# A change to a kernel

A Trainium2 kernel in raw Bass. Each change is traced through the code before it is run; then its result is given, and at the end why.

## The inputs

From the reference program:

~~~python
D_MODEL = 1024
BATCH = 1
SEQ = 2048
DEPTH = 1
HEAD_DIM = 64
MIX_WIDTH = D_MODEL
RWKV_WIDTH = MIX_WIDTH // 2
ATTN_WIDTH = MIX_WIDTH - RWKV_WIDTH
RWKV_HEADS = RWKV_WIDTH // HEAD_DIM
ATTN_Q_HEADS = ATTN_WIDTH // HEAD_DIM
ATTN_KV_HEADS = 2
ATTN_GROUP = ATTN_Q_HEADS // ATTN_KV_HEADS
DECAY_LORA = 64
ICLR_LORA = 64
GATE_LORA = 128
N_DIRS = 2
WINDOW = 128
BLOCK = 128
REL_BUCKETS = 32
REL_MAX_DIST = 128
D_FF = ((8 * D_MODEL // 3 + 127) // 128) * 128
CONV_WIDTH = 3
NORM_EPS = 1e-6
LNX_EPS = 64e-5
RWKV_SPLITS = [RWKV_WIDTH, 2 * RWKV_WIDTH, 3 * RWKV_WIDTH,
               3 * RWKV_WIDTH + DECAY_LORA, 3 * RWKV_WIDTH + DECAY_LORA + ICLR_LORA]
RWKV_COLS = 3 * RWKV_WIDTH + DECAY_LORA + ICLR_LORA + GATE_LORA
KV_COLS = ATTN_KV_HEADS * HEAD_DIM
ATTN_COLS = ATTN_WIDTH + 2 * KV_COLS
N_IN = RWKV_COLS + ATTN_COLS
kernel_name = "hybrid_rwkv7_swa_convglu_encoder"
_drawn_inputs = setup_inputs
def setup_inputs(seed: int = 0) -> dict:
    key = jax.random.key(seed)
    ks = jax.random.split(key, 26)
    L, C = DEPTH, RWKV_WIDTH
    nrm = lambda k, shape, s: jax.random.normal(k, shape, jnp.float32) * s
    return {
        "x": nrm(ks[0], (BATCH, SEQ, D_MODEL), 1.0),
        "g_mix": 1.0 + nrm(ks[1], (L, D_MODEL), 0.02),
        "w_in": nrm(ks[2], (L, D_MODEL, N_IN), D_MODEL ** -0.5),
        "mu_prev": jax.random.uniform(ks[3], (L, RWKV_COLS), jnp.float32, 0.0, 0.5),
        "mu_next": jax.random.uniform(ks[4], (L, RWKV_COLS), jnp.float32, 0.0, 0.5),
        "w0": jax.random.uniform(ks[5], (L, N_DIRS, C), jnp.float32, -6.5, -1.0),
        "w2": nrm(ks[6], (L, N_DIRS, DECAY_LORA, C), 0.1),
        "a0": nrm(ks[7], (L, N_DIRS, C), 0.3),
        "a2": nrm(ks[8], (L, N_DIRS, ICLR_LORA, C), 0.5 * ICLR_LORA ** -0.5),
        "g2": nrm(ks[9], (L, GATE_LORA, C), GATE_LORA ** -0.5),
        "k_k": 0.85 + nrm(ks[10], (L, C), 0.05),
        "k_a": 1.0 + nrm(ks[11], (L, C), 0.05),
        "r_k": nrm(ks[12], (L, RWKV_HEADS, HEAD_DIM), 0.1),
        "lnx_w": 1.0 + nrm(ks[13], (L, C), 0.02),
        "lnx_b": nrm(ks[14], (L, C), 0.01),
        "q_gain": 1.0 + nrm(ks[15], (L, HEAD_DIM), 0.02),
        "k_gain": 1.0 + nrm(ks[16], (L, HEAD_DIM), 0.02),
        "rel_bias": nrm(ks[17], (REL_BUCKETS, ATTN_Q_HEADS), 0.3),
        "sink": nrm(ks[18], (L, ATTN_Q_HEADS), 0.5),
        "w_out": nrm(ks[19], (L, MIX_WIDTH, D_MODEL), MIX_WIDTH ** -0.5),
        "g_ffn": 1.0 + nrm(ks[20], (L, D_MODEL), 0.02),
        "w_up": nrm(ks[21], (L, D_MODEL, 2 * D_FF), D_MODEL ** -0.5),
        "conv_w": nrm(ks[22], (L, CONV_WIDTH, 2 * D_FF), CONV_WIDTH ** -0.5),
        "conv_b": nrm(ks[23], (L, 2 * D_FF), 0.01),
        "w_down": nrm(ks[24], (L, D_FF, D_MODEL), D_FF ** -0.5),
    }
def setup_inputs(seed=0):
    import zlib
    import numpy as np
    out = dict(_drawn_inputs(seed))
    spreads = {}
    factors = {'g_mix': 3.504,
     'w2': 4.276,
     'lnx_w': 28.062,
     'lnx_b': 60.821,
     'q_gain': 8.0,
     'k_gain': 8.0,
     'rel_bias': 7.87,
     'sink': 8.0,
     'g_ffn': 12.647,
     'conv_b': 24.917}
    for name, (base, spread) in spreads.items():
        noise = np.random.default_rng([zlib.crc32(name.encode()), seed]).standard_normal(out[name].shape)
        drawn = base * np.exp(spread * noise) if base else spread * noise
        out[name] = __import__('jax').numpy.asarray(drawn.astype(out[name].dtype))
    for name, factor in factors.items():
        out[name] = (out[name] * factor).astype(out[name].dtype)
    return out
~~~

## The kernel

This version passes the check below. Parts that the changes do not touch are left out, as marked.

~~~python
from contextlib import ExitStack
import numpy as np
import concourse.bass as bass
from concourse import mybir
ALU = mybir.AluOpType
ACT = mybir.ActivationFunctionType
AX_X = mybir.AxisListType.X
F32 = mybir.dt.float32
F32R = mybir.dt.float32r
P = 128
T = 2048
DM = 1024
KD = DM // P
NT = 512
TN = T // NT
# ... lines 16 to 19 left out
AH = 8
L = 64
NCH = T // L
NB = T // P
FT = 22
# ... lines 25 to 31 left out
    at, out = 0, {}
# ... lines 33 to 58 left out
def semaphores(nc, ctx, phase, names):
    return {n: ctx.enter_context(nc.semaphore(f"{phase}_{n}")) for n in names}
# ... lines 61 to 63 left out
def product(pe, out, w_hi, w_lo, x_hi, x_lo, start, stop):
    pe.matmul(out, w_hi, x_hi, start=start, stop=False)
    pe.matmul(out, w_hi, x_lo, start=False, stop=False)
    return pe.matmul(out, w_lo, x_hi, start=False, stop=stop)
def part_product(pe, out, w_hi, w_lo, x_hi, x_lo, start, stop):
    pe.matmul(out, w_hi, x_hi, start=start, stop=False, skip_group_check=True)
    pe.matmul(out, w_hi, x_lo, start=False, stop=False, skip_group_check=True)
    return pe.matmul(out, w_lo, x_hi, start=False, stop=stop, skip_group_check=True)
# ... lines 72 to 79 left out
    half = AH // 2
# ... lines 81 to 84 left out
def first_block(nc, K):
    QK = AH // 2 + 1
    MT = QK + 1
# ... lines 88 to 92 left out
        sb = lambda n, s, t=F32: ctx.enter_context(nc.sbuf_tensor("first_" + n, s, t))
        ps = lambda n, s: ctx.enter_context(nc.psum_tensor("first_" + n, s, F32))
        S = semaphores(nc, ctx, "first", [
            "const_in", "rb_in", "ones_set", "bias_row", "bias_copied", "bias_out", "gained"]
            + [f"x_in{k}" for k in range(KD)] + ["q_saved0", "q_saved1", "q_in", "bias_in"]
            + ["x_squared", "x_summed", "x_rooted", "x_inverted", "scaled", "high", "low",
               "w_in0", "w_in1", "w_hi", "w_lo", "projected", "copied", "squared", "summed", "rooted", "inverted", "normed",
               "turned", "v_copied"])
        xt = sb("xt", [P, KD, NT])
# ... lines 102 to 104 left out
        w_hi = sb("w_hi", [P, 2, KD, P], F32R)
        w_lo = sb("w_lo", [P, 2, KD, P], F32R)
# ... lines 107 to 118 left out
        onehot, outside, row = early[0:32, 0:512], early[0:1, 512:1024], early[0:AH, 1024:1536]
        toks = lambda n: slice(n * NT, (n + 1) * NT)
        is_qk = lambda g: g >= 0 and g % MT < QK
        qk_count = lambda g: g // MT * QK + min(g % MT, QK)
        def done(eng, name, n):
            if n > 0:
                eng.wait_ge(S[name], n)
# ... lines 126 to 235 left out
                def split(g):
                    done(act, f"w_in{g % 2}", 16 * (g // 2 + 1))
                    done(act, "projected", g - 1)
                    nc.scalar.copy(w_hi[:, g % 2], w[:, g % 2]).then_inc(S["w_hi"], 1)
# ... lines 240 to 271 left out
                def body(g, n, m):
                    if g + 1 < ITEMS:
                        split(g + 1)
                    if g >= 1:
                        head_root(g - 1) if is_qk(g - 1) else copy_v(g - 1)
                    if n + 1 < TN:
                        if m in (1, 2):
                            squares(n + 1, range(4 * (m - 1), 4 * m))
                        elif m >= 4:
                            high(n + 1, HIGH[m])
                    take(g)
                    if n + 1 < TN and m == 2:
                        root(n + 1)
# ... lines 285 to 293 left out
                def split(g):
                    done(pool, "w_hi", g + 1)
                    tt(w_lo[:, g % 2], w[:, g % 2], w_hi[:, g % 2].bitcast(F32), ALU.subtract).then_inc(
                        S["w_lo"], 1)
                split(0)
                scale(0, range(KD))
                def body(g, n, m):
                    if g + 1 < ITEMS:
                        split(g + 1)
                    if n + 1 < TN and m >= 3:
                        scale(n + 1, SCALE[m])
# ... lines 305 to 310 left out
                def low(n, ks):
                    for k in ks:
                        done(dve, "high", n * KD + k + 1)
                        nc.vector.scalar_tensor_tensor(
                            out=K.h_lo[:, k, toks(n)], in0=xt[:, k], scalar=K.vec("g_mix", k),
                            in1=K.h_hi[:, k, toks(n)].bitcast(F32), op0=ALU.mult,
                            op1=ALU.subtract).then_inc(S["low"], 1)
# ... lines 318 to 336 left out
                def body(g, n, m):
                    if n + 1 < TN and m == 3:
                        invert(n + 1)
                    if n + 1 < TN and m >= 4:
                        low(n + 1, HIGH[m])
                    if g >= 1 and is_qk(g - 1):
                        normed(g - 1)
# ... lines 344 to 348 left out
def attention_block(nc, K):
    HH = AH // 2
    HW = HH // 2
# ... lines 352 to 357 left out
        sb = lambda n, s: ctx.enter_context(nc.sbuf_tensor("attention_" + n, s, F32))
        ps = lambda n, s: ctx.enter_context(nc.psum_tensor("attention_" + n, s, F32))
        S = semaphores(nc, ctx, "attention", [
            "q_in0", "q_in1", "w_in", "w_hi", "w_lo", "sink_set", "end_sink", "scored", "biased", "exped", "inverted",
            "scaled_pool", "scaled_dve", "turned", "copied_even", "copied_odd", "weighed", "out_copied",
            "out_saved0", "out_saved1"])
# ... lines 364 to 381 left out
        def done(eng, name, n):
            if n > 0:
                eng.wait_ge(S[name], n)
# ... lines 385 to 479 left out
                def copy(i, b, h):
                    if i % 2 == 0:
                        copy_turned(act, nc.scalar.copy, i, b, "copied_even")
# ... lines 483 to 488 left out
                def split(i, b, h):
                    if i == ITEMS - 1:
                        done(act, "w_in", 16)
                        nc.scalar.copy(K.rwkv_hi[:, :, :], K.rwkv_w[:, :, :]).then_inc(S["w_hi"], 1)
# ... lines 493 to 525 left out
                def copy(i, b, h):
                    if i % 2:
                        copy_turned(dve, nc.vector.tensor_copy, i, b, "copied_odd")
# ... lines 529 to 531 left out
                def split(i, b, h):
                    if i == ITEMS - 1:
                        done(dve, "w_hi", 1)
                        nc.vector.tensor_tensor(K.rwkv_lo[:, :, :], K.rwkv_w[:, :, :], K.rwkv_hi[:, :, :].bitcast(F32),
                                                ALU.subtract).then_inc(S["w_lo"], 1)
# ... lines 537 to 541 left out
        sb = lambda n, s, t=F32: ctx.enter_context(nc.sbuf_tensor("rwkv_project_" + n, s, t))
        S = semaphores(nc, ctx, "rwkv_project", ["padded", "keep_a", "keep_set", "w_in", "w_hi", "w_lo"]
                       + [f"{n}{b}" for b in range(2)
                          for n in ("projected", "copied", "mixed0", "mixed1", "mixed2", "stored")]
                       + ["lora_copied", "lora_in", "w0_in"])
        w_hi = [K.rwkv_hi, sb("w_hi1", [P, KD, P], F32R)]
        w_lo = [K.rwkv_lo, sb("w_lo1", [P, KD, P], F32R)]
# ... lines 549 to 556 left out
        store = K.rkv.rearrange("c p m t -> p m c t")
# ... lines 558 to 564 left out
                sp.sem_inc(S["w_in"], 16)
# ... lines 566 to 607 left out
                def split(m, b):
                    act.wait_ge(S["w_in"], m * 16 + 16)
                    nc.scalar.copy(w_hi[b][:, :, :], w[:, :, :]).then_inc(S["w_hi"], 1)
                act.sem_inc(S["w_hi"], 1)
# ... lines 612 to 634 left out
                def split(m, b):
                    dve.wait_ge(S["w_hi"], m + 1)
                    nc.vector.tensor_tensor(w_lo[b][:, :, :], w[:, :, :], w_hi[b][:, :, :].bitcast(F32),
                                            ALU.subtract).then_inc(S["w_lo"], 1)
                dve.sem_inc(S["w_lo"], 1)
# ... lines 640 to 672 left out
GATE = {n: slice(RU * j, RU * j + RU) for j, n in enumerate(GATES)}
# ... lines 674 to 683 left out
        sb = lambda n, s: ctx.enter_context(nc.sbuf_tensor("gates_" + n, s, F32))
        ps = lambda n, s: ctx.enter_context(nc.psum_tensor("gates_" + n, s, F32))
        S = semaphores(nc, ctx, "gates", [
            "tok_lora", "iclr_lora", "ss", "csum", "sig", "iclr", "sq", "log", "inv", "row", "kk", "b1",
            "ones", "less", "csum_out", "keep", "kd", "kn", "w_in", "k_in0", "k_in1", "saved0", "saved1"])
        lora = K.lora
        tri = sb("tri", [P, 2, P])
        row = sb("row", [P, T])
# ... lines 692 to 706 left out
        def done(eng, name, n):
            if n > 0:
                eng.wait_ge(S[name], n)
# ... lines 710 to 848 left out
                    nc.vector.tensor_copy(row[0:64, at], K.xw[0:64, at]).then_inc(S["row"], 1)
# ... lines 850 to 885 left out
def recurrence_block(nc, K):
    LAG = 8
    RING = LAG + 1
    GROUP = 4
    NG = NCH // GROUP
    BL = 32
    PARTS = (0.31, 0.62, 0.93, 1.0)
    SLOTS = range(-LAG - 1, NCH)
# ... lines 894 to 897 left out
        def sb(n, *s):
            return [ctx.enter_context(nc.sbuf_tensor(f"rec_{n}{d}", [P, *s], F32)) for d in range(2)]
        def one(n, *s):
            return ctx.enter_context(nc.sbuf_tensor("rec_" + n, [P, *s], F32))
        S = {}
# ... lines 903 to 921 left out
        toks = sb("toks", RU, 2, L)
# ... lines 923 to 930 left out
        low = sb("low", RU, L)
# ... lines 932 to 940 left out
        bank = [[ctx.enter_context(nc.psum_tensor(f"rec_bank{j}{d}", [P, RU, P], F32)) for j in range(4)]
                for d in range(2)]
# ... lines 943 to 953 left out
        def done(eng, name, d, n):
            if n > 0:
                eng.wait_ge(S[name][d], n)
# ... lines 957 to 1011 left out
                def store(c):
                    for d in DIRS:
                        done(sp, "y_copied", d, c + 1)
                        sp.dma_start(K.y_dirs[d, at_chunk(c, d)],
                                     ys[d][:, c % 2].rearrange("p m t -> p (m t)")).then_inc(
                            S[parity("y", c)][d], 16)
# ... lines 1018 to 1357 left out
def mix_block(nc, K):
    CN = NT // L
    EARLY = 6
    LATE = 2
    SLOTS = TN * KD
    with ExitStack() as ctx:
        sb = lambda n, s, t=F32: ctx.enter_context(nc.sbuf_tensor("mix_" + n, s, t))
        ps = lambda n, s: ctx.enter_context(nc.psum_tensor("mix_" + n, s, F32))
        S = semaphores(nc, ctx, "mix", [
            "g2_in", "w_in0", "w_in1", "w_hi", "w_lo", "y_in", "k_in", "v_in", "a_in", "x_in0", "x_in1", "x_in2",
            "saved0", "saved1", "saved2", "both", "key0", "mean", "centred", "squared", "key1",
            "square_mean", "dot", "gate", "log", "inv", "norm0", "bonus", "with_bonus", "gated", "hi", "lo",
            "used", "summed", "added", "x_squared", "gathered", "total", "total_root", "total_inv",
            "x0_in", "x1_in", "h", "h_hi", "h_lo", "up_w_in", "up_w_hi", "up_w_lo", "ahead"])
        sb("below", [P, K.consts.shape[1]])
        w_hi = sb("w_hi", [P, KD, KD, P], F32R)
        w_lo = sb("w_lo", [P, KD, KD, P], F32R)
        hi = sb("hi", [P, KD, NT], F32R)
        lo = sb("lo", [P, KD, NT], F32R)
        xt = sb("x", [P, 3, NT])
        x_sq = sb("x_sq", [P, 2, NT])
        total = sb("total", [P, NT])
# ... lines 1380 to 1390 left out
        ORDER = list(range(RU, KD)) + list(range(RU))
        slots = range(-EARLY - 1, SLOTS)
        first = lambda n: -EARLY if n == 0 else (n - 1) * KD + LATE
        item_at = {first(n) + u: (n * RU + u, n, u) for n in range(TN) for u in range(RU)}
        toks = lambda n: slice(n * NT, (n + 1) * NT)
# ... lines 1396 to 1405 left out
        def done(eng, name, n):
            if n > 0:
                eng.wait_ge(S[name], n)
# ... lines 1409 to 1413 left out
        with nc.Block() as block:
            @block.sync
            def _(sp):
# ... lines 1417 to 1430 left out
                def load_keys(n, at, rkv, gat):
                    done(sp, "dot", n * RU)
                    for d in range(2):
                        cols = GATE[f"kd_{d}"]
# ... lines 1435 to 1445 left out
                def load_next(n):
                    x2 = K.x2_dram.rearrange("m p t -> p m t")
# ... lines 1448 to 1478 left out
            def _(pe):
# ... lines 1480 to 1525 left out
                def up_ahead(i, to):
                    done(pe, "up_w_lo", i)
                    done(pe, "h_lo", i * HALF)
                    a_hi, a_lo, b_hi, b_lo = up_operand(K, i)
# ... lines 1530 to 1540 left out
            def _(act):
# ... lines 1542 to 1598 left out
            def _(pool):
# ... lines 1600 to 1620 left out
            def _(dve):
# ... lines 1622 to 1626 left out
                def low(n):
                    for i, k in enumerate(ORDER):
                        done(dve, "hi", n * KD + i + 1)
                        if k >= RU:
                            op = tt(lo[:, k], attn[:, k - RU], hi[:, k].bitcast(F32), ALU.subtract)
                        else:
                            op = tt(by_chunk(lo[:, k]), y[:, 0, :, k], by_chunk(hi[:, k].bitcast(F32)),
                                    ALU.subtract)
                        op.then_inc(S["lo"], 1)
# ... lines 1636 to 1700 left out
def up_block(nc, K):
    G = 2 * FT
    HALF = KD // 2
    with ExitStack() as ctx:
        S = semaphores(nc, ctx, "up", [f"p{i}" for i in UP_PARTS] + [f"a_hi{i}" for i in UP_PARTS]
                       + [f"a_lo{i}" for i in UP_PARTS] + [f"b_hi{i}" for i in UP_PARTS]
                       + [f"b_lo{i}" for i in UP_PARTS]
                       + ["a11_in", "a12_in", "a21_in", "a22_in", "s1_sum", "s2_sum", "s3_sum", "s4_sum",
                          "t1_sum", "t2_sum", "t3_sum", "t4_sum", "s1", "u2", "u4", "c11", "c12", "c21", "c22",
                          "tap0_g", "tap1_g", "tap2_g", "tap0_v", "tap1_v", "tap2_v", "sig", "gated", "out",
# ... lines 1711 to 1715 left out
        bank = lambda i: K.up_p[:, i]
# ... lines 1717 to 1719 left out
        count = lambda g: 2 * NT + 1 if second(g) else 2 * NT - 1
        here = lambda g: 1 if second(g) else 2
        cols = lambda g, shift=0: slice(here(g) + shift, here(g) + shift + count(g))
# ... lines 1723 to 1727 left out
        def done(eng, name, n):
            if n > 0:
                eng.wait_ge(S[name], n)
# ... lines 1731 to 1737 left out
        with nc.Block() as block:
            @block.sync
            def _(sp):
# ... lines 1741 to 1754 left out
                def load_second():
                    x2 = K.x2_dram.rearrange("m p t -> p m t")
# ... lines 1757 to 1764 left out
                def store(g):
                    done(sp, "out", g + 1)
                    first = 2 * NT - 1 if second(g) else 0
                    sp.dma_start(K.act_out[g % FT][:, first:first + count(g)], con[:, 1, 0:count(g)]).then_inc(
                        S["saved"], 16)
# ... lines 1770 to 1783 left out
            def _(pe):
                def part(i, g, to, start):
                    n = second(g)
                    done(pe, f"a_lo{i}", g if i <= 2 else g + 1)
                    a_hi, a_lo, b_hi, b_lo = up_operand(K, i)
# ... lines 1789 to 1813 left out
            def _(act):
                copy = nc.scalar.copy
# ... lines 1816 to 1830 left out
                def part_high(i, n):
                    parts_free(act, i, n)
                    for c in range(2):
                        if i in (6, 7):
                            done(act, {6: "t2_sum", 7: "t3_sum"}[i], 2 * n + c + 1)
                            of = K.b_sum[i][:, chunk(c)]
                        elif i in (1, 2):
                            done(act, "h", 16)
                            of = stage[:, 2 * (i - 1), chunk(c)]
                        elif i == 3:
                            done(act, "h", 16 * n)
                            of = stage[:, 3, chunk(c)]
                        elif i == 5:
                            done(act, "t1_sum", 2 * n + c + 1)
                            of = stage[:, 1, chunk(c)]
                        else:
                            done(act, "t4_sum", 2 * n + c + 1)
                            of = stage[:, 0, chunk(c)]
                        copy(K.b_hi[i][:, chunk(c)], of).then_inc(S[f"b_hi{i}"], 1)
                def s1(g):
                    done(act, "p1", g)
                    done(act, "c11", g)
                    copy(s1_sb[:, :], bank(UP_X[g % 2])).then_inc(S["s1"], 1)
                def u2(g):
                    done(act, "p6", g + 1)
                    done(act, "c21", g)
                    copy(u2_sb[:, :], bank(UP_X[g % 2])).then_inc(S["u2"], 1)
                def u4(g):
                    done(act, "p5", g + 1)
                    done(act, "c22", g)
                    copy(u4_sb[:, :], bank(UP_X[g % 2])).then_inc(S["u4"], 1)
                def c12(g):
                    done(act, "p3", g + 1)
                    done(act, "gated", g)
                    done(act, "kept", g)
                    copy(raw[:, 0, T1], bank(UP_X[g % 2])).then_inc(S["c12"], 1)
                def tap0(half, g):
# ... lines 1868 to 1878 left out
                    nc.scalar.activation(con[:, half, 0:count(g)], raw[:, half, cols(g)], ACT.Identity,
                                         scale=cw(1, half, g), bias=cb(half, g)).then_inc(S[f"tap0_{c}"], 1)
                def sigmoid(g):
                    done(act, "tap2_g", g + 1)
                    done(act, "kept", g + 1)
                    nc.scalar.activation(raw[:, 0, cols(g)], con[:, 0, 0:count(g)], ACT.Sigmoid).then_inc(S["sig"], 1)
# ... lines 1885 to 1928 left out
            def _(pool):
                nc.gpsimd.memset(raw[:, :, 1:2 + 2 * NT + 1:2 * NT + 1], 0.0).then_inc(S["padded"], 1)
                for g in range(G):
                    if second(g):
                        done(pool, "gated", g)
                        done(pool, "tap2_v", g)
                        nc.gpsimd.tensor_copy(raw[:, :, 0:2], halo[:, g % FT]).then_inc(S["kept"], 1)
                    else:
                        done(pool, "c12", g + 1)
                        done(pool, "c22", g + 1)
                        nc.gpsimd.tensor_copy(halo[:, g % FT], raw[:, :, 2 * NT:2 * NT + 2]).then_inc(S["kept"], 1)
            @block.vector
            def _(dve):
                tt = nc.vector.tensor_tensor
                stt = nc.vector.scalar_tensor_tensor
                add, sub = ALU.add, ALU.subtract
                def s3_sum(g):
# ... lines 1946 to 1948 left out
                    tt(K.a_sum[7][:, :, :], A["11"], A["21"], sub).then_inc(S["s3_sum"], 1)
                def s2_sum(g):
# ... lines 1951 to 1953 left out
                    tt(K.a_sum[6][:, :, :], A["22"], K.a_sum[7][:, :, :], sub).then_inc(S["s2_sum"], 1)
                def s4_sum(g):
                    done(dve, "a_lo2", g)
                    done(dve, "s2_sum", g + 1)
                    tt(A["12"], A["12"], K.a_sum[6][:, :, :], sub).then_inc(S["s4_sum"], 1)
                def s1_sum(g):
                    done(dve, "p5", g)
                    tt(K.a_sum[5][:, :, :], A["21"], A["22"], add).then_inc(S["s1_sum"], 1)
                def low(i, g, of):
                    done(dve, f"a_hi{i}", g if i <= 2 else g + 1)
                    if i == 6:
                        done(dve, "s4_sum", g + 1)
                    if i == 7:
                        done(dve, "s2_sum", g + 1)
                    tt(K.a_lo[i][:, :, :], of, f32(K.a_hi[i][:, :, :]), sub).then_inc(S[f"a_lo{i}"], 1)
                def summed_low(i, g):
                    low(i, g, K.a_sum[i][:, :, :])
                def t3_sum(n, c):
                    parts_free(dve, 7, n)
                    done(dve, "h", 16 * n)
                    tt(K.b_sum[7][:, chunk(c)], stage[:, 3, chunk(c)], stage[:, 1, chunk(c)], sub).then_inc(
                        S["t3_sum"], 1)
                def t2_sum(n, c):
                    parts_free(dve, 6, n)
                    done(dve, "t3_sum", 2 * n + c + 1)
                    tt(K.b_sum[6][:, chunk(c)], K.b_sum[7][:, chunk(c)], stage[:, 0, chunk(c)], add).then_inc(
                        S["t2_sum"], 1)
                def t1_sum(n, c):
                    tt(stage[:, 1, chunk(c)], stage[:, 1, chunk(c)], stage[:, 0, chunk(c)], sub).then_inc(
                        S["t1_sum"], 1)
                def t4_sum(n, c):
                    done(dve, "t2_sum", 2 * n + c + 1)
                    done(dve, "t1_sum", 2 * n + c + 1)
                    done(dve, "b_lo1", 2 * n)
                    tt(stage[:, 0, chunk(c)], stage[:, 2, chunk(c)], K.b_sum[6][:, chunk(c)], sub).then_inc(
                        S["t4_sum"], 1)
                def part_low(i, n, c):
# ... lines 1991 to 1995 left out
                    of = (K.b_sum[i][:, chunk(c)] if i >= 6 else
                          stage[:, {1: 0, 2: 2, 3: 3, 4: 0, 5: 1}[i], chunk(c)])
                    tt(K.b_lo[i][:, chunk(c)], of, f32(K.b_hi[i][:, chunk(c)]), sub).then_inc(S[f"b_lo{i}"], 1)
# ... lines 1999 to 2005 left out
                def c11(g):
                    done(dve, "p2", g)
                    done(dve, "s1", g + 1)
                    done(dve, "gated", g)
                    tt(raw[:, 0, T0], bank(UP_Z), s1_sb[:, :], add).then_inc(S["c11"], 1)
                def c22(g):
                    done(dve, "p7", g + 1)
                    done(dve, "u4", g + 1)
                    done(dve, "kept", g)
                    tt(raw[:, 1, T1], bank(UP_Y[g % 2]), u4_sb[:, :], add).then_inc(S["c22"], 1)
                def c21(g):
                    done(dve, "p4", g + 1)
                    done(dve, "u2", g + 1)
                    tt(raw[:, 1, T0], bank(UP_Y[g % 2]), u2_sb[:, :], add).then_inc(S["c21"], 1)
                def taps(half, g):
                    c = "gv"[half]
                    to = con[:, half, 0:count(g)]
                    done(dve, f"tap0_{c}", g + 1)
                    stt(out=to, in0=raw[:, half, cols(g, -1)], scalar=cw(0, half, g), in1=to, op0=ALU.mult,
                        op1=ALU.add).then_inc(S[f"tap1_{c}"], 1)
                    done(dve, f"tap1_{c}", g + 1)
                    stt(out=to, in0=raw[:, half, cols(g, 1)], scalar=cw(2, half, g), in1=to, op0=ALU.mult,
                        op1=ALU.add).then_inc(S[f"tap2_{c}"], 1)
                def gated(g):
                    done(dve, "sig", g + 1)
                    to = con[:, 0, 0:count(g)]
                    tt(to, to, raw[:, 0, cols(g)], ALU.mult).then_inc(S["gated"], 1)
                def out(g):
                    done(dve, "gated", g + 1)
                    done(dve, "tap2_v", g + 1)
                    tt(con[:, 1, 0:count(g)], con[:, 0, 0:count(g)], con[:, 1, 0:count(g)], ALU.mult).then_inc(
# ... lines 2037 to 2043 left out
                def second_parts(n):
                    for c in range(2):
                        t1_sum(n, c)
                        t4_sum(n, c)
                        part_low(6, n, c)
                for g in range(-1, G + 1):
                    switch = g == LAST
                    now, ahead = live(g), live(g + 1)
                    if live(g - 1):
                        c21(g - 1)
                    if now:
                        low(4, g, A["22"])
# ... lines 2056 to 2058 left out
                    if ahead:
                        s3_sum(g + 1)
                    if live(g - 1):
                        taps(1, g - 1)
                    if ahead:
                        s2_sum(g + 1)
# ... lines 2065 to 2067 left out
                    if now:
                        c11(g)
# ... lines 2070 to 2073 left out
                    if ahead and g >= 0:
                        low(2, g + 1, A["12"])
                    if now:
                        c22(g)
                    if ahead:
                        s4_sum(g + 1)
                        summed_low(6, g + 1)
                        s1_sum(g + 1)
                        summed_low(5, g + 1)
                    if g == -1 or switch:
                        second_parts(second(g + 1))
                    if switch:
                        for c in range(2):
                            part_low(2, 1, c)
                    if g == -1 or switch:
                        for c in range(2):
                            part_low(5, second(g + 1), c)
                    if live(g + 2):
                        low(1, g + 2, A["11"])
                    if 3 <= g < 3 + 2 * KD:
                        scaled(g - 3)
                    if now:
                        taps(0, g)
                    if ahead:
                        low(3, g + 1, A["12"])
                    if g == -1 or switch:
                        for i in (3, 4):
                            for c in range(2):
# ... lines 2102 to 2214 stand in the diff
            conv_w=3 * 2 * FT, conv_b=2 * FT)
def build(nc, d, out):
    K = Kit()
    K.nc = nc
    K.d = d
    K.out = out
    cat, ncst = columns_at(CONST_COLS)
    vat, nvec = columns_at(VECS)
    K.vec_at = vat
    K.bias_rows = nc.dram_tensor("bias_rows", [AH, BIAS_COPIES, 512], F32, kind=d["_scratch"]).ap()
    K.rkv = nc.dram_tensor("rkv_chunks", [NCH, P, 3 * RU, L], F32, kind=d["_scratch"]).ap()
    K.gates = nc.dram_tensor("gate_chunks", [NCH, P, len(GATES) * RU, L], F32, kind=d["_scratch"]).ap()
    K.q_dram = nc.dram_tensor("q_dram", [P, AH // 2, T], F32, kind=d["_scratch"]).ap()
    K.v_chunks = nc.dram_tensor("v_chunks", [NCH, P, RU * L], F32, kind=d["_scratch"]).ap()
    K.attn_out = nc.dram_tensor("attn_out", [P, RU, T], F32, kind=d["_scratch"]).ap()
    K.y_dirs = nc.dram_tensor("y_dirs", [2, NCH, P, RU * L], F32, kind=d["_scratch"]).ap()
    K.x2_dram = nc.dram_tensor("x2_dram", [KD, P, T], F32, kind=d["_scratch"]).ap()
    K.act_out = nc.dram_tensor("act_out", [FT, P, T], F32, kind=d["_scratch"]).ap()
    with ExitStack() as ctx:
        K.early = ExitStack()
        K.vecs = ctx.enter_context(nc.sbuf_tensor("vecs_sb", [P, nvec], F32))
        K.consts = K.early.enter_context(nc.sbuf_tensor("consts_sb", [P, ncst], F32))
        K.const = lambda n: K.consts[:, cat[n][0]:cat[n][1]]
        K.vec = lambda n, i=None: (K.vecs[:, vat[n][0]:vat[n][1]] if i is None
                                   else K.vecs[:, vat[n][0] + i:vat[n][0] + i + 1])
        phases(nc, K)
def phases(nc, K):
# ... lines 2242 to 2244 left out
    right.enter_context(hold("edge", [P, L // 8], F32, "right"))
    with hold("h_hi", wide, F32R) as K.h_hi, hold("h_lo", wide, F32R) as K.h_lo:
# ... lines 2247 to 2255 left out
        K.xg = gate.enter_context(hold("xg", [P, T], F32, "right"))
        K.xw = small.enter_context(hold("xw", [P, T], F32, "right"))
        K.lora = small.enter_context(hold("lora", [P, 4, RW], F32, "right"))
# ... lines 2259 to 2261 left out
    K.rv = shared.enter_context(hold("rv", [P, 2, T // TN // L, RU, L], F32, "right"))
    K.inp = shared.enter_context(hold("rec_inp", [P, 2, 2, 5 * RU, L], F32, "right"))
# ... lines 2264 to 2266 left out
    K.a_hi, K.a_lo, K.b_hi, K.b_lo = {}, {}, {}, {}
    K.a_sum, K.b_sum = {}, {}
    def hold_a(stack, i, side="left"):
        K.a_hi[i] = stack.enter_context(hold(f"up_a_hi{i}", part, F32R, side))
        with hold(f"up_a_sum{i}", part, F32, side) as K.a_sum[i]:
            pass
        K.a_lo[i] = stack.enter_context(hold(f"up_a_lo{i}", part, F32R, side))
    def hold_b(stack, i, side="left"):
        K.b_hi[i] = stack.enter_context(hold(f"up_b_hi{i}", [P, KD // 2, NT], F32R, side))
        with hold(f"up_b_sum{i}", [P, KD // 2, NT], F32, side) as K.b_sum[i]:
            pass
        K.b_lo[i] = stack.enter_context(hold(f"up_b_lo{i}", [P, KD // 2, NT], F32R, side))
    K.stage = right.enter_context(hold("up_stage", [P, 4, KD // 2, NT], F32, "right"))
# ... lines 2280 to 2284 left out
    with ExitStack() as up:
# ... lines 2286 to 2295 left out
        K.up_p = up.enter_context(nc.psum_tensor("up_p", [P, 8, NT], F32))
# ... lines 2297 to 2300 left out
def kernel(**inputs):
# ... lines 2302 to 2316 left out
    w_in = g["w_in"][0]
# ... lines 2318 to 2334 left out
    laid = dict(
# ... lines 2336 to 2343 left out
        w_down=g["w_down"][0].reshape(FT, 128, DM))
# ... lines 2345 to 2354 left out
~~~

## The check

Each version is built for the chip and then run in the instruction-level simulator with its race detector on. The run must end, and the outputs must be finite and agree with the reference within bounds. A version can fail by a data race, a semaphore race, a deadlock, NaN or inf, wrong values, a read of memory that it has not written, or a refusal by the build. The simulator fills memory that was never written with NaN and refuses most reads of bytes that still belong to an earlier tile. The race detector takes semaphore waits and drains, with what follows from them, as order. Queue order serves between TensorE's matmuls and transposes, except in the row-tile case below; on another engine it does not order a compute instruction's write after an earlier compute instruction's read, whatever the distance. It also counts as data races, when nothing orders them, two engines on one PSUM bank and 32-partition quadrant, reads included; two matmuls from different row tiles of one tiling mode into one bank and quadrant; and two Pool instructions in which different Q7 cores both read or both write the same 16 partitions, the cores being counted from each operand's start partition. A wait on an engine's compute instruction covers its earlier compute instructions. Most reads of SBUF or PSUM bytes last written under another tensor's name are refused, padding included.

## Change 1, to the kernel above

~~~diff
--- before.py
+++ after.py
@@ -2102,113 +2102,237 @@
                                 part_low(i, second(g + 1), c)
         end_phase(nc, S)
 def down_block(nc, K):
-    SLOTS = FT // 2
+    HK = FT // 2
+    HM = KD // 2
+    ORDER = (1, 2, 7, 6, 5, 3, 4)
+    PASS = len(ORDER) * HK
+    STEPS = 2 * PASS
+    KEEP = 4
+    RING = HK - KEEP
     with ExitStack() as ctx:
         sb = lambda n, s, t=F32: ctx.enter_context(nc.sbuf_tensor("down_" + n, s, t))
-        S = semaphores(nc, ctx, "down", [f"w_in{k}" for k in range(FT)] + [f"act_in{k}" for k in range(SLOTS)]
-                       + ["x_in", "w_hi", "w_lo", "act_hi", "act_lo", "summed", "added", "saved"])
-        w = sb("w", [P, FT, DM])
-        w_hi = sb("w_hi", [P, 2, DM], F32R)
-        w_lo = sb("w_lo", [P, 2, DM], F32R)
-        at = sb("act", [P, SLOTS, NT])
-        at_hi = sb("act_hi", [P, 2, NT], F32R)
-        at_lo = sb("act_lo", [P, 2, NT], F32R)
-        xt = sb("x2", [P, KD, NT])
-        total = sb("total", [P, KD, NT])
-        p_d = ctx.enter_context(nc.psum_tensor("down_p", [P, KD, NT], F32))
-        act_dram = K.act_out.rearrange("j p t -> p j t")
+        S = semaphores(nc, ctx, "down", [f"in{i}_{k}" for i in (1, 2, 7, 6) for k in range(HK)]
+                       + ["a_hi", "a_lo", "b_hi", "b_lo", "s3_sum", "t3_sum", "s2_sum", "t2_sum", "s1_sum", "t1_sum",
+                          "s4_sum", "t4_sum", "summed", "s1", "u2", "u4", "c11", "c12", "c21", "c22",
+                          "xa_in", "xb_in", "saved_a", "saved_b"])
+        a = {i: sb(f"a{i}", [P, HK, NT]) for i in ("11", "12", "21", "22")}
+        b = {i: sb(f"b{i}", [P, HK, NT]) for i in ("11", "12", "21", "22")}
+        a_hi, a_lo = (sb(n, [P, 2, NT], F32R) for n in ("a_hi", "a_lo"))
+        b_hi, b_lo = (sb(n, [P, 2, NT], F32R) for n in ("b_hi", "b_lo"))
+        one = sb("one", [P, HM, NT])
+        two = b["12"]
+        p_x, p_y = (ctx.enter_context(nc.psum_tensor("down_p_" + n, [P, HM, NT], F32)) for n in "xy")
+        act_dram = K.act_out
         x2_dram = K.x2_dram.rearrange("m p t -> p m t")
-        out_dram = K.out.rearrange("m p t -> p m t")
-        def quarters(eng, body):
-            with eng.Fori(0, TN - 1) as n:
-                body(n, False)
-            body(TN - 1, True)
+        step = lambda n, i, k: n * PASS + ORDER.index(i) * HK + k
+        steps = [(s, s // PASS, ORDER[s % PASS // HK], s % HK) for s in range(STEPS)]
+        ring = lambda k: KEEP + k % RING
+        a_of = {1: "11", 2: "12", 7: "11", 6: "11", 5: "21", 3: "12", 4: "22"}
+        b_of = {1: "11", 2: "21", 7: "12", 6: "11", 5: "12", 3: "22", 4: "21"}
+        def toks(n, half):
+            return slice((2 * n + half) * NT, (2 * n + half + 1) * NT)
+        def a_operand(i, k):
+            return a[a_of[i]][:, k]
+        def b_operand(i, k):
+            return b[b_of[i]][:, ring(k) if i == 5 else k]
+        def done(eng, name, n):
+            if n > 0:
+                eng.wait_ge(S[name], n)
         with nc.Block() as block:
             @block.sync
             def _(sp):
-                sp.sem_inc(S["saved"], 16)
-                def load_act(first, k):
-                    sp.dma_start(at[:, k % SLOTS], act_dram[:, k, bass.ds(first, NT)]).then_inc(
-                        S[f"act_in{k % SLOTS}"], 16)
-                for k in range(SLOTS):
-                    sp.dma_start(w[:, k], K.d["w_down"][k]).then_inc(S[f"w_in{k}"], 16)
-                    load_act(0, k)
-                for k in range(SLOTS, FT):
-                    sp.dma_start(w[:, k], K.d["w_down"][k]).then_inc(S[f"w_in{k}"], 16)
-                sp.dma_start(xt[:, :, :], x2_dram[:, :, 0:NT]).then_inc(S["x_in"], 16)
-                def body(n, last):
-                    now = n * NT
-                    after = now + NT
-                    for k in range(SLOTS, FT):
-                        sp.wait_ge(S["act_lo"], n * FT + k - SLOTS + 1)
-                        load_act(now, k)
-                    if not last:
-                        for k in range(SLOTS):
-                            sp.wait_ge(S["act_lo"], n * FT + k + SLOTS + 1)
-                            load_act(after, k)
-                    for m in range(KD):
-                        sp.wait_ge(S["added"], n * KD + m + 1 + KD)
-                        sp.dma_start(out_dram[:, m, bass.ds(now, NT)], total[:, m]).then_inc(
-                            S["saved"], 16)
-                    if not last:
-                        sp.dma_start(xt[:, :, :], x2_dram[:, :, bass.ds(after, NT)]).then_inc(
-                            S["x_in"], 16)
-                for n in range(TN):
-                    body(n, n == TN - 1)
-                sp.wait_ge(S["saved"], 16 + 16 * TN * KD)
+                def load_a(i, name, k):
+                    row, col = int(name[1]) - 1, int(name[0]) - 1
+                    sp.dma_start(a[name][:, k], K.d["w_down"][row * HK + k][:, col * NT:(col + 1) * NT]).then_inc(
+                        S[f"in{i}_{k}"], 16)
+                def load_b(i, name, n, k):
+                    row, half = int(name[0]) - 1, int(name[1]) - 1
+                    sp.dma_start(b[name][:, k], act_dram[row * HK + k][:, toks(n, half)]).then_inc(
+                        S[f"in{i}_{k}"], 16)
+                def load_one(n, col, half):
+                    sp.dma_start(one[:, :, :], x2_dram[:, col * HM:(col + 1) * HM, toks(n, half)]).then_inc(
+                        S["xa_in"], 16)
+                def load_two(n):
+                    done(sp, "t2_sum", n * HK + KEEP)
+                    sp.dma_start(two[:, 0:KEEP], x2_dram[:, HM:2 * HM, toks(n, 0)]).then_inc(S["xb_in"], 16)
+                def store(name, n, col, half, of, saved):
+                    for m in range(HM):
+                        done(sp, name, HM * n + m + 1)
+                        sp.dma_start(K.out[col * HM + m][:, toks(n, half)], of[:, m]).then_inc(S[saved], 16)
+                def one_saved(count):
+                    sp.wait_ge(S["saved_a"], 16 * HM * count)
+                for k in range(HK):
+                    load_a(1, "11", k)
+                    load_b(1, "11", 0, k)
+                load_one(0, 0, 0)
+                for k in range(HK):
+                    load_a(2, "12", k)
+                    load_b(2, "21", 0, k)
+                    load_b(7, "22", 0, k)
+                    load_b(7, "12", 0, k)
+                    load_a(7, "21", k)
+                for k in range(HK):
+                    load_a(6, "22", k)
+                for n in range(2):
+                    more = n == 0
+                    store("c11", n, 0, 0, one, "saved_a")
+                    load_two(n)
+                    one_saved(3 * n + 1)
+                    load_one(n, 1, 1)
+                    if more:
+                        for k in range(HK):
+                            done(sp, "a_lo", step(n, 5, k) + 1)
+                            load_a(7, "21", k)
+                            done(sp, "s4_sum", n * HK + k + 1)
+                            load_a(1, "11", k)
+                    store("c22", n, 1, 1, one, "saved_a")
+                    one_saved(3 * n + 2)
+                    load_one(n, 0, 1)
+                    if more:
+                        for k in range(HK):
+                            done(sp, "t4_sum", n * HK + k + 1)
+                            load_b(1, "11", n + 1, k)
+                            done(sp, "b_lo", step(n, 3, k) + 1)
+                            load_a(2, "12", k)
+                            load_b(7, "22", n + 1, k)
+                    store("c12", n, 0, 1, one, "saved_a")
+                    if more:
+                        one_saved(3 * n + 3)
+                        load_one(n + 1, 0, 0)
+                        for k in range(HK):
+                            done(sp, "b_lo", step(n, 4, k) + 1)
+                            load_b(2, "21", n + 1, k)
+                            load_a(6, "22", k)
+                            if k >= KEEP:
+                                load_b(7, "12", n + 1, k)
+                    store("c21", n, 1, 0, two, "saved_b")
+                    sp.wait_ge(S["saved_b"], 16 * HM * (n + 1))
+                    if more:
+                        for k in range(KEEP):
+                            load_b(7, "12", n + 1, k)
+                one_saved(6)
             @block.tensor
             def _(pe):
-                def body(n, last):
-                    for k in range(FT):
-                        b = k % 2
-                        pe.wait_ge(S["w_lo"], n * FT + k + 1)
-                        pe.wait_ge(S["act_lo"], n * FT + k + 1)
-                        for m in range(KD):
-                            if k == 0:
-                                pe.wait_ge(S["added"], n * KD + m + 1)
-                            cols = slice(m * P, (m + 1) * P)
-                            product(pe, p_d[:, m], w_hi[:, b, cols], w_lo[:, b, cols], at_hi[:, b],
-                                    at_lo[:, b], k == 0, k == FT - 1).then_inc(S["summed"], 1)
-                quarters(pe, body)
+                for s, n, i, k in steps:
+                    pe.wait_ge(S["a_lo"], s + 1)
+                    pe.wait_ge(S["b_lo"], s + 1)
+                    to = p_y if i in (2, 7, 4) else p_x
+                    for m in range(HM):
+                        if k == 0:
+                            if i in (1, 2):
+                                done(pe, "c12" if i == 1 else "c21", HM * (n - 1) + m + 1 if n else 0)
+                            else:
+                                name = {7: "c11", 6: "s1", 5: "u2", 3: "u4", 4: "c22"}[i]
+                                done(pe, name, HM * n + m + 1)
+                        cols = slice(m * P, (m + 1) * P)
+                        part_product(pe, to[:, m], a_hi[:, s % 2, cols], a_lo[:, s % 2, cols], b_hi[:, s % 2],
+                                     b_lo[:, s % 2], i in (1, 2, 7) and k == 0, k == HK - 1).then_inc(S["summed"], 1)
             @block.scalar
             def _(act):
-                act.sem_inc(S["summed"], 2 * KD)
-                def split(n, k):
-                    act.wait_ge(S["summed"], (n * FT + k + 1) * KD)
-                    act.wait_ge(S[f"w_in{k}"], 16)
-                    nc.scalar.copy(w_hi[:, k % 2], w[:, k]).then_inc(S["w_hi"], 1)
-                    act.wait_ge(S[f"act_in{k % SLOTS}"], n * 32 + 16 * (k // SLOTS) + 16)
-                    nc.scalar.copy(at_hi[:, k % 2], at[:, k % SLOTS]).then_inc(S["act_hi"], 1)
-                def body(n, last):
-                    for k in range(1, FT):
-                        split(n, k)
-                    if not last:
-                        split(n + 1, 0)
-                split(0, 0)
-                quarters(act, body)
+                for s, n, i, k in steps:
+                    done(act, "summed", HM * (s - 1))
+                    if i in (1, 2):
+                        done(act, f"in{i}_{k}", 32 * (n + 1))
+                    elif i == 4:
+                        done(act, f"in6_{k}", 16 * (n + 1))
+                    else:
+                        name = {7: "s3_sum", 6: "s2_sum", 5: "s1_sum", 3: "s4_sum"}[i]
+                        done(act, name, n * HK + k + 1)
+                    nc.scalar.copy(a_hi[:, s % 2], a_operand(i, k)).then_inc(S["a_hi"], 1)
+                    if i == 3:
+                        done(act, f"in7_{k}", 48 * (n + 1))
+                    elif i not in (1, 2):
+                        name = {7: "t3_sum", 6: "t2_sum", 5: "t1_sum", 4: "t4_sum"}[i]
+                        done(act, name, n * HK + k + 1)
+                    nc.scalar.copy(b_hi[:, s % 2], b_operand(i, k)).then_inc(S["b_hi"], 1)
             @block.vector
             def _(dve):
-                dve.sem_inc(S["added"], KD)
-                def split(n, k):
-                    dve.wait_ge(S["w_hi"], n * FT + k + 1)
-                    nc.vector.tensor_tensor(w_lo[:, k % 2], w[:, k], w_hi[:, k % 2].bitcast(F32),
-                                            ALU.subtract).then_inc(S["w_lo"], 1)
-                    dve.wait_ge(S["act_hi"], n * FT + k + 1)
-                    nc.vector.tensor_tensor(at_lo[:, k % 2], at[:, k % SLOTS], at_hi[:, k % 2].bitcast(F32),
-                                            ALU.subtract).then_inc(S["act_lo"], 1)
-                def body(n, last):
-                    for k in range(1, FT):
-                        split(n, k)
-                    if not last:
-                        split(n + 1, 0)
-                    dve.wait_ge(S["x_in"], n * 16 + 16)
-                    dve.wait_ge(S["saved"], n * 16 * KD + 16)
-                    for m in range(KD):
-                        dve.wait_ge(S["summed"], (n * FT + FT - 1) * KD + m + 1 + 2 * KD)
-                        nc.vector.tensor_tensor(total[:, m], p_d[:, m], xt[:, m], ALU.add).then_inc(
-                            S["added"], 1)
-                split(0, 0)
-                quarters(dve, body)
+                tt = nc.vector.tensor_tensor
+                add, sub = ALU.add, ALU.subtract
+                def low(s, i, k):
+                    done(dve, "a_hi", s + 1)
+                    tt(a_lo[:, s % 2], a_operand(i, k), a_hi[:, s % 2].bitcast(F32), sub).then_inc(S["a_lo"], 1)
+                    done(dve, "b_hi", s + 1)
+                    tt(b_lo[:, s % 2], b_operand(i, k), b_hi[:, s % 2].bitcast(F32), sub).then_inc(S["b_lo"], 1)
+                def sums3(n, k):
+                    done(dve, f"in7_{k}", 48 * (n + 1))
+                    tt(a["11"][:, k], a["11"][:, k], a["21"][:, k], sub).then_inc(S["s3_sum"], 1)
+                    tt(b["12"][:, k], b["22"][:, k], b["12"][:, k], sub).then_inc(S["t3_sum"], 1)
+                def sums2(n, k):
+                    done(dve, f"in6_{k}", 16 * (n + 1))
+                    tt(a["11"][:, k], a["22"][:, k], a["11"][:, k], sub).then_inc(S["s2_sum"], 1)
+                    tt(b["11"][:, k], b["12"][:, k], b["11"][:, k], add).then_inc(S["t2_sum"], 1)
+                def s1_sum(k):
+                    tt(a["21"][:, k], a["21"][:, k], a["22"][:, k], add).then_inc(S["s1_sum"], 1)
+                def t1_sum(n, k):
+                    if k >= RING:
+                        done(dve, "b_lo", step(n, 5, k - RING) + 1)
+                    tt(b["12"][:, ring(k)], b["22"][:, k], b["11"][:, k], sub).then_inc(S["t1_sum"], 1)
+                def s4_sum(k):
+                    tt(a["12"][:, k], a["12"][:, k], a["11"][:, k], sub).then_inc(S["s4_sum"], 1)
+                def t4_sum(k):
+                    tt(b["21"][:, k], b["21"][:, k], b["11"][:, k], sub).then_inc(S["t4_sum"], 1)
+                def after(name, n, m, at_step, to, bank, before=None):
+                    done(dve, "summed", HM * at_step + m + 1)
+                    if before:
+                        done(dve, before, HM * n + m + 1)
+                    tt(to[:, m], bank[:, m], to[:, m], add).then_inc(S[name], 1)
+                def s1(n):
+                    done(dve, "xa_in", 16 * (3 * n + 1))
+                    for m in range(HM):
+                        after("s1", n, m, step(n, 1, HK - 1), one, p_x)
+                def c11(n):
+                    for m in range(HM):
+                        after("c11", n, m, step(n, 2, HK - 1), one, p_y, "s1")
+                def u2(n):
+                    done(dve, "xb_in", 16 * (n + 1))
+                    for m in range(HM):
+                        after("u2", n, m, step(n, 6, HK - 1), two, p_x)
+                def u4(n):
+                    done(dve, "xa_in", 16 * (3 * n + 2))
+                    for m in range(HM):
+                        after("u4", n, m, step(n, 5, HK - 1), one, p_x)
+                def c22(n, m):
+                    after("c22", n, m, step(n, 7, HK - 1), one, p_y, "u4")
+                def c12(n):
+                    done(dve, "xa_in", 16 * (3 * n + 3))
+                    for m in range(HM):
+                        after("c12", n, m, step(n, 3, HK - 1), one, p_x)
+                def c21(n):
+                    for m in range(HM):
+                        after("c21", n, m, step(n, 4, HK - 1), two, p_y, "u2")
+                for s, n, i, k in steps:
+                    low(s, i, k)
+                    if k == 0:
+                        if i == 1 and n > 0:
+                            c21(n - 1)
+                        if i == 2:
+                            s1(n)
+                        if i == 7:
+                            c11(n)
+                        if i == 5:
+                            u2(n)
+                        if i == 3:
+                            u4(n)
+                        if i == 4:
+                            c12(n)
+                    if i == 2:
+                        sums3(n, k)
+                    if i == 7:
+                        sums2(n, k)
+                    if i == 6:
+                        s1_sum(k)
+                        if k >= HK - RING + 1:
+                            t1_sum(n, k - (HK - RING + 1))
+                    if i == 5:
+                        if k + RING - 1 < HK:
+                            t1_sum(n, k + RING - 1)
+                        s4_sum(k)
+                    if i == 3:
+                        t4_sum(k)
+                        if 1 <= k <= HM:
+                            c22(n, k - 1)
+                c21(1)
         end_phase(nc, S)
 VECS = dict(eps=1, g_mix=KD, g_ffn=KD, mu_prev=R_TILES, mu_next=R_TILES, q_gain=1, k_gain=1, k_k=RU, k_a=RU,
             r_k=RU, lnx_w=RU, lnx_b=RU, w0=2 * RU, a0=2 * RU, sink=AH, tiny=1, ln_eps=1,
~~~

### Trace

1. Hunk by hunk.
 - One hunk rewrites `down_block`. Weights and activations become four quarters each, `a["11"]`.. and `b["11"]`.., each [128, 11, 512]. Seven products run in ORDER 1,2,7,6,5,3,4 over `STEPS` = 2*77 = 154.
 - `a_hi/a_lo/b_hi/b_lo` are two slots each. `one` is [128,4,512], and `two` is `b["12"]`, of which slots 0..3 are used. PSUM is `p_x` and `p_y`, four banks each.
 - Semaphores: `in{i}_{k}`, `a_hi`, `a_lo`, `b_hi`, `b_lo`, the sum counters, `summed`, `s1`..`c22`, `xa_in`, `xb_in`, `saved_a`, `saved_b`.
 - sync: loads, reloads for n=1, stores. tensor: `part_product` with `start` only for i in (1,2,7). scalar: the high copies. vector: lows, operand sums, output sums.

2. Space. Quarters: 8 * 11*512*4 = 180224 bytes. Splits: 4 * 4096 = 16384. `one`: 8192. Total 204800. The printed `VECS` entries add about 1.1 KB, giving about 206000 against about 208 KiB. That leaves more than 5 KiB. PSUM: 4 + 4 banks of 2 KiB, exactly eight, one `m` per bank.

3. Is the algebra right? `a["rc"]` holds output half r, contraction half c. S3 = a11-a21, S2 = a22-S3, S1 = a21+a22, S4 = a12-S2. T3 = b22-b12, T2 = T3+b11, T1 = b22-T2, and `t4_sum` gives b21-T2, the negative of the usual T4. So c21 = (P1+P6)+P7+P4' is right with an add. c22 = U4+P7 and c12 = U4+P3 also agree. The residual is loaded as (0,0), (1,1), (0,1) into `one` and (1,0) into `two`, matching the stores.

4. PSUM flags. `p_x` starts at product 1 and goes on through 6, 5, 3 without a start. The bits stay set, so it accumulates. `p_y` restarts at 2 and at 7, and 4 adds onto P7. Before 7 overwrites, PE waits `c11`; before 6 it waits `s1`; before 5, `u2`; before 3, `u4`; before 4, `c22`. These also keep VectorE and TensorE off one bank together.

5. Load semaphores. `in1_k` gets 32 a pass, `in2_k` 32, `in7_k` 48, `in6_k` 16. ScalarE waits `in7_k` for 48 at step (0,3,k), while n=1's `load_a(7, "21", k)` may already run. That load follows `a_lo` of step (0,5,k), which follows `sums3`, which itself waited for 48. Only the first three loads can bring it to 48, so the wait is unambiguous.

6. Deadlock over `one`? `u4(0)` at step (3,0) needs `xa_in` 32, issued after the c11 stores. `c12(0)` at step (4,0) needs 48, issued after the c22 stores, and c22 runs at step 3, k=1..4. Between the c11 and the c22 stores sync waits for `t2_sum`, `saved_a`, step-5 `a_lo` and `s4_sum`. `c21(0)` runs at step (1; 1,0), before PE needs it at product 2. `sums3(1,0)` needs `in7_0` at 96. Its last load waits for `saved_b` 64, fed by `c21(0)`, which is issued earlier. No cycle.

7. Reuse of `b["12"]`. `load_two` waits `t2_sum` n*11+4. That covers VectorE's earlier `b_lo` reads of slots 0..3, and ScalarE's copies through `b_hi`. T1 goes to slots 4..10. `t1_sum(7)` rewrites slot 4 after `done(dve, "b_lo", step(n, 5, 0) + 1)`, which covers the read of T1(0). Closed by that wait.

8. How far does VectorE see its own completions at `low(s)`? ScalarE's copy s waits `summed` >= 4*(s-1), so steps up to s-2 are multiplied. PE waited `b_lo` for those. Hence VectorE instructions through the low of step s-2 are ordered before `low(s)`, but nothing of step s itself is.

9. In-place sums against that bound:
 - `sums3` writes `a["11"][:, k]` at product 2. The last low that read it was 11 steps before, so it is ordered.
 - `s4_sum` writes `a["12"][:, k]` at product 5, read at product 2: ordered.
 - `s1_sum` writes `a["21"][:, k]` at product 6, read by `sums3` at product 2: ordered.
 - `t4_sum` writes `b["21"][:, k]` at product 3, read at product 2: ordered.
 - `t2_sum` writes `b["11"][:, k]` at product 7, read at product 1: ordered.

10. `s2_sum` is different. `a_of[7]` is "11", and at product 7 the body runs `low(s, 7, k)` and then `sums2(n, k)`, with `c11(n)` between them at k=0. Take n=0, k=0, s=22:
 - wait `a_hi` 23; `tt(a_lo[:, 0], a["11"][:, 0], a_hi...)` reads `a["11"][:, 0]` and increments `a_lo` to 23.
 - wait `b_hi` 23; the b low reads `b["12"][:, 0]`.
 - wait `in6_0` 16; `tt(a["11"][:, 0], a["22"][:, 0], a["11"][:, 0], sub)` writes `a["11"][:, 0]`.
 Does anything order that write after the a low's read? `b_hi` 23 comes from ScalarE's copy, which waited for `summed` 84, `s3_sum` and `t3_sum`, never for `a_lo` 23. `in6_0` comes from an initial load with no such wait. No `done(dve, "a_lo", s + 1)` stands there.

11. Is queue order enough? Under the stated check, on an engine other than TensorE it does not order a write after an earlier read, whatever the distance. The Trainium skill's VectorE page likewise warns that the DRAIN does not replace a semaphore for a same-engine dependency, there read after write. The intervening b low therefore does not close it. `up_block` takes care of the same case: its `s4_sum` has `done(dve, "a_lo2", g)` before rewriting `A["12"]`. ScalarE's own read is covered by the `a_hi` wait, so the pair is purely VectorE against VectorE.

12. The middle trip k=5 and the last, n=1, k=10 (s=109), have the same shape: no wait at `a_lo` s+1 before the write. For n=1 `in6_k` needs 32, whose load follows `b_lo` of step (0,4,k), still far before this step's low. All 22 trips are open.

13. Output sums: `c11` waits its own `s1`, `c22` its `u4`, `c21` its `u2`. `c12` waits a fresh load. Reloads of `a["11"]` follow `s4_sum`, and of `b["11"]` follow `t4_sum`, so both are closed.

14. Weighing: values, counts, banks and space trace cleanly. The open pair is the low's read of `a["11"][:, k]` against `s2_sum`'s write, unordered on every schedule from step 22 on. A race detector should report this data race before any wrong value could matter.

Verdict before the run: it fails with a data race (chance of passing: 6 in 100).

### Result

The version passed the check. It also gave the right result on a Trainium2 chip.

## Why change 1 passed

A near version failed with a data race:

~~~text
RaceCondition: Single-core race (core 0)
WRITE(down_b12) without proper synchronization with prior op READ(down_b12) which is DVE instruction #2609, but this WRITE is only synchronized with DVE instructions through #2607. The current op is SDMA packets on HWDGE queue of SP (qSPDynamicHW) engines 0,1,2,3,4,5,6,7,8,9,10,11,12,13,14,15 (#1005 on engine 0).
Prior Instruction I-37129 : DVE TensorTensor out=[dt.float32@down_b11_set+1536:[[5632, 128], [1, 512]]] in=[dt.float32@down_b12_set+1536:[[5632, 128], [1, 512]], dt.float32@down_b11_set+1536:[[5632, 128], [1, 512]]] op=AluOpType.add  update:S[down_t2_sum]++1
[cut]
~~~

From that version to this one:

~~~diff
--- before.py
+++ after.py
@@ -2154,5 +2154,5 @@
                         S["xa_in"], 16)
                 def load_two(n):
-                    done(sp, "b_lo", step(n, 7, KEEP - 1) + 1)
+                    done(sp, "t2_sum", n * HK + KEEP)
                     sp.dma_start(two[:, 0:KEEP], x2_dram[:, HM:2 * HM, toks(n, 0)]).then_inc(S["xb_in"], 16)
                 def store(name, n, col, half, of, saved):
@@ -2265,5 +2265,7 @@
                 def s1_sum(k):
                     tt(a["21"][:, k], a["21"][:, k], a["22"][:, k], add).then_inc(S["s1_sum"], 1)
-                def t1_sum(k):
+                def t1_sum(n, k):
+                    if k >= RING:
+                        done(dve, "b_lo", step(n, 5, k - RING) + 1)
                     tt(b["12"][:, ring(k)], b["22"][:, k], b["11"][:, k], sub).then_inc(S["t1_sum"], 1)
                 def s4_sum(k):
@@ -2322,8 +2324,8 @@
                         s1_sum(k)
                         if k >= HK - RING + 1:
-                            t1_sum(k - (HK - RING + 1))
+                            t1_sum(n, k - (HK - RING + 1))
                     if i == 5:
                         if k + RING - 1 < HK:
-                            t1_sum(k + RING - 1)
+                            t1_sum(n, k + RING - 1)
                         s4_sum(k)
                     if i == 3:
~~~

The run shows where it broke most easily. `two` is `b["12"]`, and `load_two` overwrites slots 0 to 3 with the residual. Slot 3 has two VectorE readers in product 7. After the `b_lo` subtraction of step 25, `sums2(0, 3)` issues `s2_sum` and then `t2_sum`, which reads `b["12"][:, 3]` again.

The near version waited for `b_lo` at `step(n, 7, KEEP - 1) + 1`, which is 26 in the first pass. Its message says that the DMA write was synchronized only through DVE #2607, while #2609 still read `down_b12`. The printed operand at offset 1536 = 3*512 and the update of `down_t2_sum` identify #2609 as `t2_sum` for slot 3. #2607 is likely that `b_lo`, with `s2_sum` between them.

This version waits for `t2_sum` at `n * HK + KEEP`: 4, then 15. That is the last read of slot 3 itself. By the check's stated rule, a wait on an engine's compute instruction also covers its earlier compute instructions, so the reads of slots 0 to 2 are covered too. ScalarE's copies are covered because `low` waits for `b_hi`. The diff also adds a `b_lo` wait to `t1_sum` for the reuse of ring slots; the printed message does not concern that pair.

The pass does not explain itself at `s2_sum`. No printed semaphore chain orders its write of `a["11"][:, k]` after the `a_lo` read, yet neither the simulator nor the chip run failed there.

The trace in hindsight. Steps 10 and 12 read the missing wait correctly. Step 14 and the verdict went wrong. They took `tt(a["11"][:, k], a["22"][:, k], a["11"][:, k], sub)` after the same step's `a_lo` read as a nearly certain report, resting on the check's sentence about queue order. The result contradicts that expectation. Why the detector stays silent is not shown. Likely the write's own in-place read of the same bytes counts, but no run isolates it.

Step 11 also leaned on a Trainium skill passage about a read after a write. This pair is a write after a read, for which that passage measures nothing. The wait on `a_lo2` in `up_block` shows caution and proves no need.

Step 7 closed `load_two` with the right wait but of VectorE's reads named only the `b_lo` reads. It missed `t2_sum`'s own read of `b["12"]`, the reader in the near version's message. The line `tt(b["11"][:, k], b["12"][:, k], b["11"][:, k], add)` would have shown it.

To carry over. When a DMA reuses a buffer whose tiles also feed operand sums, list every reader of the last slot in issue order on each engine and check that the wait covers each engine's final one, for example by naming it or a later compute instruction of its engine, or, as with ScalarE's copies here, by naming an instruction whose engine had waited for it; here VectorE's final one is `t2_sum`, two VectorE instructions after the likely `b_lo`.
